# A change to a kernel

A Trainium2 kernel in raw Bass. Each change is traced through the code before it is run; then its result is given, and at the end why.

## The inputs

From the reference program:

~~~python
D_MODEL = 1024
BATCH = 1
SEQ = 512
DEPTH = 2
CHUNK = 64
Q_BLOCK = 128
EPS = 1e-6
NEG_INF = -1e30
MLA_HEADS = 8
QK_NOPE = 64
QK_ROPE = 32
V_HEAD = 64
Q_LORA = 256
KV_LORA = 128
ROPE_THETA = 10000.0
MLA_WIDTH = MLA_HEADS * V_HEAD
POOL_WINDOWS = (2, 4, 8, 16)
POOL_GROUPS = 4
POOL_GROUP_DIM = 64
POOL_WIDTH = POOL_GROUPS * POOL_GROUP_DIM
POOL_MAX_WIN = 16
SGU_BLOCK = 128
SGU_GROUPS = 4
SGU_GROUP_DIM = 64
SGU_WIDTH = SGU_GROUPS * SGU_GROUP_DIM
CONV_K = 3
CONV_WIDTH = 256
N_BRANCH = 4
D_FF = ((8 * D_MODEL + 3 * 256 - 1) // (3 * 256)) * 256
IN_SIZES = (Q_LORA, KV_LORA, QK_ROPE, POOL_WIDTH, SGU_WIDTH, SGU_WIDTH,
            CONV_WIDTH, CONV_WIDTH, CONV_WIDTH, N_BRANCH * D_MODEL)
IN_WIDTH = sum(IN_SIZES)
DEPTH_2 = 1
GRID_W = 64
CTX_LEN = 256
NA_HEADS = 8
NA_HEAD_DIM = 64
NA_WIN_ROWS = 8
NA_WIN_COLS = 16
GLA_HEADS = 4
GLA_DK = 64
GLA_DV = 128
GLA_GATE_RANK = 16
GLA_GATE_TAU = 16.0
GLA_LOG_ALPHA_MIN = -1.0
GLA_CHUNK = 64
N_MOD = 6
def setup_inputs(seed=0):
    out = dict(first_inputs(seed))
    for name, value in second_inputs(seed + 1).items():
        if name != "x":
            out[name + "_2"] = value
    return out
def setup_inputs(seed=0):
    import zlib
    import numpy as np
    out = dict(_drawn_inputs(seed))
    spreads = {}
    factors = {'g_cq': 7.263,
     'g_ckv': 4.575,
     'ctx_2': 5.787,
     'c_ctx_2': 3.493,
     'b_mod_2': 6.276,
     'norm1_g_2': 8.0,
     'norm2_g_2': 8.0,
     'na_q_norm_g_2': 8.0,
     'na_k_norm_g_2': 8.0,
     'na_rpb_2': 8.0,
     'gla_w_alpha_2': 6.223,
     'gla_b_alpha_2': 4.224,
     'gla_norm_g_2': 8.0,
     'w_branch_na_2': 2.981}
    for name, (base, spread) in spreads.items():
        noise = np.random.default_rng([zlib.crc32(name.encode()), seed]).standard_normal(out[name].shape)
        drawn = base * np.exp(spread * noise) if base else spread * noise
        out[name] = __import__('jax').numpy.asarray(drawn.astype(out[name].dtype))
    for name, factor in factors.items():
        out[name] = (out[name] * factor).astype(out[name].dtype)
    return out
~~~

## The kernel

This version passes the check below. Parts that the changes do not touch are left out, as marked.

~~~python
import numpy as np
import concourse.bass as bass
from concourse import mybir
from contextlib import ExitStack
F32 = mybir.dt.float32
F32R = mybir.dt.float32r
ALU = mybir.AluOpType
ACT = mybir.ActivationFunctionType
AXX = mybir.AxisListType.X
P, S, D, KT, TT = 128, 512, 1024, 8, 4
DEPTH, HEADS, FT, CTX = 2, 8, 22, 256
EPS = 1e-6
SCALE_MLA = (64 + 32) ** -0.5
BL = 140
B_CQ, B_KR, B_PIN, B_SU, B_SV, B_CVC, B_CVX, B_CVB = 0, 3, 5, 7, 9, 11, 13, 15
B_UQN, B_UQR, B_UKV, B_HEAD, B_BRA, B_OUT, B_FFN, B_DOWN = 17, 18, 19, 20, 52, 64, 72, 116
# ... lines 17 to 22 left out
BANK_USES = tuple(_t)
B2 = DEPTH * BL
# ... lines 25 to 31 stand in the diff
            ("kn3", 12), ("knc3", 12)]
EARLY_2 += [(n, 16) for n in ("vn0", "vn1", "vn2", "vn3", "vn4", "vn5")]
EARLY_2 += [(f"kb{j}", None) for j in range(6)]
# ... lines 35 to 59 left out
S_GLA, S_NAQ, S_NAK, S_BA, S_WA, N_SECOND = 1426, 1427, 1428, 1429, 1433, 1433 + 512
M_SHIFT1, M_GATE1, M_SHIFT2, M_SHIFT1C = (0, 0), (0, 8), (0, 16), (0, 24)
M_SCALE1, M_SCALE2, M_GATE2, M_SCALE1C = (1, 0), (1, 8), (1, 16), (1, 24)
G_PRE_MIX, G_CQ, G_CKV, POOL_SCALE, G_SGU, CONV_W, G_POST_MIX, G_PRE_FFN, G_POST_FFN = 0, 8, 10, 11, 13, 15, 21, 29, 37
W_POOL, W_SGU, B_SGU, N_PARAM = 45, 45 + 256, 45 + 256 + 512, 45 + 256 + 512 + 256
C_IDENT, C_ONES, C_ROPE, C_INV, C_WIN, C_EPS, C_MASKQ, C_MASKK, N_CONST = 0, 128, 256, 768, 800, 802, 803, 931, 1059
class Count:
    def __init__(self, sem):
        self.sem, self.base, self.n, self.outer = sem, 0, 0, []
    def inc(self, ins):
        ins.then_inc(self.sem, 1)
        self.n += 1
    def value(self):
        return self.base + self.n
    def enter(self, reg, per):
        self.outer.append((self.base, self.n, per))
        self.base, self.n = self.base + self.n + per * reg, 0
    def leave(self, rounds):
        base, n, per = self.outer.pop()
        assert self.n == per, (self.sem, self.n, per)
        self.base, self.n = base, n + per * rounds
def build(nc, io):
    NB = io["weights"].shape[0]
    ctx = ExitStack()
    with ctx:
# ... lines 85 to 89 left out
        def keep(name, shape, dt=F32):
            t = at(name, shape, top[0], dt)
            top[0] += (nbytes(shape) + 63) // 64 * 64
            return t
        resid = keep("resid", [P, KT, S])
        act_hi_at, act_lo_at = top[0], top[0] + KT * S * 4
        act_hi, act_lo = keep("act_hi", [P, KT, S], F32R), keep("act_lo", [P, KT, S], F32R)
        w_raw = keep("w_raw", [P, 2, 1024])
        w_hi, w_lo = keep("w_hi", [P, 2, 1024], F32R), keep("w_lo", [P, 2, 1024], F32R)
        tmp = keep("tmp", [P, 4, S])
        params_at = top[0]
        params = keep("params", [P, N_PARAM])
        const = keep("const", [P, N_CONST])
        spread = keep("spread", [P, 8, P])
        root, rroot = keep("root", [P, 8]), keep("rroot", [P, 8])
# ... lines 105 to 111 stand in the diff
        gain1, gain1_c, gain2 = keep("gain1", [P, 8]), keep("gain1_c", [P, 8]), keep("gain2", [P, 8])
        root_k, rroot_k = keep("root_k", [P, 48]), keep("rroot_k", [P, 48])
        root_q, rroot_q, q_scale = keep("root_q", [P, 32]), keep("rroot_q", [P, 32]), keep("q_scale", [P, 8, TT])
# ... lines 115 to 150 left out
        rows, rows_pos = region(phase)
        f_hi = at("f_hi", [P, FT, S], rows_pos[0], F32R)
        f_lo = at("f_lo", [P, FT, S], rows_pos[0] + FT * S * 4, F32R)
        y = at("y", [P, KT, S], act_hi_at)
# ... lines 155 to 162 stand in the diff
        ctx_tok = at("ctx_tok", [P, 2, D], second_at - 8 * KB)
# ... lines 164 to 169 left out
        hc_hi, hc_lo = lay("hc_hi", [P, KT, CTX], 46, F32R), lay("hc_lo", [P, KT, CTX], 54, F32R)
        ctx_n = lay("ctx_n", [P, KT, CTX], 62)
        la, cum = lay("la", [P, 4, 768], 70), lay("cum", [P, 4, 768], 82)
        ctx_sq = lay("ctx_sq", [P, KT, CTX], 70)
# ... lines 174 to 181 left out
        bias = lay("bias", [P, 2, 16, 64], 48)
# ... lines 183 to 195 left out
        ident, ones = const[:, C_IDENT:C_IDENT + P], const[:, C_ONES:C_ONES + P]
        rope = const[:, C_ROPE:C_ROPE + S]
        inv16 = const[:, C_INV:C_INV + 32].rearrange("p (c t) -> p c t", c=2)
        eps = const[:, C_EPS:C_EPS + 1]
# ... lines 200 to 202 left out
        def col(start, j):
            return params[:, start + j:start + j + 1]
        bank = [ctx.enter_context(nc.psum_tensor(f"bank{i}", [P, 512], F32)) for i in range(8)]
        def sem(name):
            return ctx.enter_context(nc.semaphore(name))
        const_loaded, params_loaded, x_loaded = sem("const_loaded"), sem("params_loaded"), sem("x_loaded")
        raw_loaded = [sem("raw_loaded0"), sem("raw_loaded1")]
# ... lines 210 to 217 stand in the diff
        pooled_ready, sv_root, vn_ready, conv_ready, small_done, sgu_ready, br_hi_ready, br_lo_ready, q_rope_ready, \
            k_rope_ready = (sem(n) for n in (
# ... lines 220 to 223 left out
        turned, turn_hi, mrg_ready, mrg_hi_ready, mrg_lo_ready = (sem(n) for n in (
            "turned", "turn_hi", "mrg_ready", "mrg_hi_ready", "mrg_lo_ready"))
        silu_done, f_hi_ready, f_lo_ready = sem("silu_done"), sem("f_hi_ready"), sem("f_lo_ready")
        k_nope_done, dve_step, out_ready, stored = sem("k_nope_done"), sem("dve_step"), sem("out_ready"), sem("stored")
        cs_loaded, cs_ready, mod_used, mod_summed, mods_done, mod_ready = (sem(n) for n in (
# ... lines 229 to 236 stand in the diff
                "exps_done", "kend_ready", "qk_ready"))
        k_rope_2, q_rope_2, k_root, k_spread, q_root, o_root, o_spread, att_ready, y_t, y_hi_ready, y_lo_ready = (
            sem(n) for n in ("k_rope_2", "q_rope_2", "k_root", "k_spread", "q_root", "o_root", "o_spread", "att_ready",
# ... lines 240 to 252 left out
        def use_2(stage, b, k, l):
            return FIRST_USE_2[stage][b] + k
        def use(stage, b, k, l):
            return BANK_USES[b] * l + FIRST_USE[stage][b] + k
# ... lines 257 to 305 left out
        def _(pe):
            mm = nc.tensor.matmul
            def product(out, slot, tile, a_hi, a_lo, start, stop):
                w = slice(tile * P, tile * P + P)
                mm(out, w_hi[:, slot, w], a_hi, start=start, stop=False)
                mm(out, w_hi[:, slot, w], a_lo, start=False, stop=False)
                return mm(out, w_lo[:, slot, w], a_hi, start=False, stop=stop)
            def product_tok(out, slot, cols, a_hi, a_lo, start, stop):
                mm(out, a_hi, w_hi[:, slot, cols], start=start, stop=False)
                mm(out, a_lo, w_hi[:, slot, cols], start=False, stop=False)
                return mm(out, a_hi, w_lo[:, slot, cols], start=False, stop=stop)
            def take(b):
# ... lines 318 to 352 stand in the diff
                        for part in range(3):
                            take(b0 + 2 * FT + 12 * i + 3 * m + part)
                            pe.wait_ge(f_lo_ready, f0 + 2 + (16 if part < 2 else FT))
                            for t in range(8 if part < 2 else FT - 16):
                                k = 8 * part + t
                                last = product(bank[m][:, :], (3 * m + part + odd) % 2, t, f_hi[:, k, :], f_lo[:, k, :],
                                               k == 0, k == FT - 1)
                            last.then_inc(blocks_done, 1)
# ... lines 361 to 396 left out
            for k in range(KT):
                if k >= 4:
                    pe.wait_ge(x_ready, k - 3)
                for tt in range(TT):
# ... lines 401 to 414 stand in the diff
                    for t in range(4):
                        last = product(out[:, :], (B_KR + half) % 2, t, act_hi[:, 4 * half + t, :],
# ... lines 417 to 483 left out
                with pe.Fori(0, HEADS // 2) as i:
                    for s in range(2):
# ... lines 486 to 519 left out
                        for qt in range(TT):
                            for kt in range(qt + 1):
                                at_t = (kt * TT - kt * (kt - 1) // 2 + qt - kt) * P
                                last = mm(bank[3][:, qt * 64:qt * 64 + 64], prob_t[:, at_t:at_t + P],
                                          v_tok[:, kt, 2 * i + s, :], start=(kt == 0), stop=(kt == qt))
# ... lines 525 to 557 stand in the diff
            def values(rel, name):
# ... lines 559 to 573 left out
            for j in range(4):
                out = take_bank(f"ctx{j}")
                for t in range(2):
                    for tt in range(2):
                        k = 2 * j + t
# ... lines 579 to 599 stand in the diff
            read_out(pe, "lr")
            read_out(pe, "lr_c")
# ... lines 602 to 733 left out
            with pe.Fori(0, 2) as i:
                for pr in range(2):
                    b0 = B2_NA + 6 * i + 3 * pr
                    slot = (B2_NA + 3 * pr) % 2
                    for s in range(2):
# ... lines 739 to 788 left out
                        na_values(2)
# ... lines 790 to 797 stand in the diff
            for k in range(KT):
# ... lines 799 to 805 left out
        def _(act):
# ... lines 807 to 816 stand in the diff
                    run(act_hi[:, k, :], tmp[:, k % 4, :], ACT.Copy).then_inc(hi_ready, 1)
            def ffn(b0, ordinal, f0):
                with act.Fori(0, FT // 2) as i:
                    for j in range(2):
                        act.wait_ge(blocks_done, b0 + 4 * i + 2 * j + 1)
# ... lines 822 to 834 stand in the diff
                    act.wait_ge(turned, 4 * l + f + 1)
                    run(at_hi[:, f, :], bank[f][:, :], ACT.Copy).then_inc(turn_hi, 1)
                with act.Fori(0, 2) as i:
                    for pr in range(2):
                        b0 = b_bra + 6 * i + 3 * pr
# ... lines 840 to 849 left out
            act.dma_start(cs[:, :, :], io["cs"]).then_inc(cs_loaded, 16)
# ... lines 851 to 860 stand in the diff
                    run(cq_raw[:, u, :], bank[u][:, :], ACT.Copy)
                    run(tmp[:, u, :], bank[u][:, :], ACT.Square).then_inc(bank_free[u], 1)
# ... lines 863 to 910 left out
                with act.Fori(0, HEADS // 2) as i:
                    for s in range(2):
# ... lines 913 to 921 left out
                        for qt in range(TT):
                            keys, at_p = (qt + 1) * P, qt * (qt + 1) // 2 * P
                            act.wait_ge(negmax_ready, 4 * h + qt + 1)
                            run(prob[:, at_p:at_p + keys], bank[4 + qt][:, 0:keys], ACT.Exp,
                                bias=negmax[:, qt:qt + 1], scale=SCALE_MLA,
# ... lines 927 to 929 left out
                        for kt, at_t in ((1, 512), (2, 896)):
                            act.wait_ge(prob_turned, 4 * h + kt + 1)
# ... lines 932 to 963 stand in the diff
                    run(act_hi[:, k, :], tmp[:, k % 4, :], ACT.Identity, bias=mod(shift, k)).then_inc(hi_ready, 1)
            apply_hi_mod(2 * DEPTH, M_SHIFT1)
# ... lines 966 to 1043 left out
            with act.Fori(0, 2) as i:
                for pr in range(2):
                    b0 = B2_NA + 6 * i + 3 * pr
                    for s in range(2):
# ... lines 1048 to 1075 left out
                        softmax(3)
                        turned_out(2)
# ... lines 1078 to 1086 stand in the diff
            act.dma_start(io["out"].rearrange("(t p) d -> p t d", p=P), x_tok[:, :, :]).then_inc(stored, 16)
            act.wait_ge(stored, 16)
        @block.vector
        def _(dve):
            step = Count(dve_step)
            v = nc.vector
# ... lines 1093 to 1107 stand in the diff
                    v.tensor_tensor(act_lo[:, k, :], tmp[:, k % 4, :], act_hi[:, k, :].bitcast(F32), ALU.subtract)\
                        .then_inc(lo_ready, 1)
# ... lines 1110 to 1116 stand in the diff
                low(KT - 1)
            def add_rows(gains, x0):
                for k in range(KT):
                    if k >= 4:
                        dve.wait_ge(x_ready, x0 + k - 3)
                    did(v.scalar_tensor_tensor(tmp[:, k % 4, :], y[:, k, :], col(gains, k), bank[6][:, :],
                                               ALU.mult, ALU.mult))
                    v.tensor_tensor(resid[:, k, :], resid[:, k, :], tmp[:, k % 4, :], ALU.add).then_inc(x_ready, 1)
            def ffn(b0, ordinal, f0):
                with dve.Fori(0, FT // 2) as i:
                    for j in range(2):
                        dve.wait_ge(blocks_done, b0 + 4 * i + 2 * j + 2)
                        dve.wait_ge(bank_free[2 * j], ordinal(2 * j) + i + 2)
                        dve.wait_ge(f_lo_ready, f0 + 2 * i + j + 1)
                        v.tensor_tensor(tmp[:, 2 + j, :], tmp[:, j, :], bank[2 * j + 1][:, :], ALU.mult)\
                            .then_inc(bank_free[2 * j + 1], 1)
                        dve.wait_ge(f_hi_ready, f0 + 2 * i + j + 1)
                        v.tensor_tensor(f_lo[:, 2 * i + j, :], tmp[:, 2 + j, :], f_hi[:, 2 * i + j, :].bitcast(F32),
                                        ALU.subtract).then_inc(f_lo_ready, 1)
            def merging(l, b_bra, which, at):
# ... lines 1137 to 1141 left out
                with dve.Fori(0, 2) as i:
                    for pr in range(2):
# ... lines 1144 to 1155 left out
                        for j in range(2):
                            m = 4 * i + 2 * pr + j
# ... lines 1158 to 1197 stand in the diff
                v.memset(credit[:, 14 + j:15 + j], 0.0).then_inc(na_pv, 1)
            for j in range(2):
                v.memset(negmax[:, j:j + 1], 0.0).then_inc(f_lo_ready, 1)
                v.memset(rinv[:, j:j + 1], 0.0).then_inc(mrg_lo_ready, 1)
            for k in range(KT):
                dve.wait_ge(x_turned, k + 1)
# ... lines 1204 to 1215 stand in the diff
                v.memset(pin[:, :, 0:16], 0.0)
                did(v.memset(cv_z[:, :, 0:2], 0.0))
                dve.wait_ge(blocks_done, BL * l + B_KR + 2)
# ... lines 1219 to 1303 left out
                with dve.Fori(0, HEADS // 2) as i:
# ... lines 1305 to 1308 left out
                    for s in range(2):
# ... lines 1310 to 1343 left out
                        v.tensor_tensor(o_tok[:, :, :].rearrange("p t (h d) -> p t h d", h=8)[:, :, m, :],
                                        bank[3][:, 0:256].rearrange("p (t d) -> p t d", t=TT),
                                        rinv[:, :].unsqueeze(2).to_broadcast([P, TT, 64]), ALU.mult)\
# ... lines 1347 to 1384 stand in the diff
                    v.scalar_tensor_tensor(act_lo[:, k, :], tmp[:, k % 4, :], mod(shift, k),
                                           act_hi[:, k, :].bitcast(F32), ALU.add, ALU.subtract).then_inc(lo_ready, 1)
# ... lines 1387 to 1401 stand in the diff
                v.scalar_tensor_tensor(hc_lo[:, k, :], ctx_n[:, k, :], mod(M_SHIFT1C, k),
                                       hc_hi[:, k, :].bitcast(F32), ALU.add, ALU.subtract).then_inc(ctx_lo, 1)
# ... lines 1404 to 1584 left out
            def add_gated(b0, per, group, stage):
                for m in range(KT):
                    dve.wait_ge(blocks_done, b0 + per * (m + 1))
                    v.scalar_tensor_tensor(resid[:, m, :], bank[m % 4][:, :], mod(group, m), resid[:, m, :],
                                           ALU.mult, ALU.add).then_inc(bank_free[m % 4], 1)
# ... lines 1590 to 1596 stand in the diff
            for k in range(KT):
# ... lines 1598 to 1604 stand in the diff
    return w.reshape(k // P, P, m // P, P).transpose(2, 1, 0, 3).reshape(m // P, P, k)
# ... lines 1606 to 1647 left out
    q_na, k_na, v_na, q_g, k_g, v_g, og, lr, m_a, m_b = np.split(w, np.cumsum(sizes)[:-1], axis=1)
    swap = (np.arange(256).reshape(8, 2, 16)[:, ::-1]).reshape(-1)
    lr = np.concatenate([lr, np.zeros((D, P - 32), np.float32)], 1)
# ... lines 1651 to 1660 left out
def mod_order():
    return [8 * g + m for g in (0, 2, 3, 1, 4, 5) for m in range(8)]
# ... lines 1663 to 1723 left out
        rows = slice(64 * (g % 2), 64 * (g % 2) + 64)
# ... lines 1725 to 1730 left out
def kernel(**inputs):
# ... lines 1732 to 1734 left out
    arrays = {
        "x": a["x"][0],
        "weights": np.concatenate([b for l in range(DEPTH) for b in layer_blocks(a, l)] + second_blocks(a)),
        "params": np.stack([layer_params(a, l) for l in range(DEPTH)]),
# ... lines 1739 to 1745 stand in the diff
    arrays = {k: np.ascontiguousarray(v) for k, v in arrays.items()}
    assert arrays["weights"].shape[0] == B2 + N_EARLY + 100
    nc = bacc.Bacc("TRN2", target_bir_lowering=False, num_devices=1)
    io = {k: nc.dram_tensor(k, v.shape, F32, kind="ExternalInput").ap() for k, v in arrays.items()}
    io["out"] = nc.dram_tensor("out", (S, D), F32, kind="ExternalOutput").ap()
# ... lines 1751 to 1753 left out
~~~

## The check

Each version is built for the chip and then run in the instruction-level simulator with its race detector on. The run must end, and the outputs must be finite and agree with the reference within bounds. A version can fail by a data race, a semaphore race, a deadlock, NaN or inf, wrong values, a read of memory that it has not written, or a refusal by the build. The simulator fills memory that was never written with NaN and refuses most reads of bytes that still belong to an earlier tile.

## Change 1, to the kernel above

~~~diff
--- before.py
+++ after.py
@@ -25,7 +25,7 @@
 N_EARLY = 29
 B2_NA, B2_BRA, B2_OUT, B2_FFN = B2 + N_EARLY, B2 + N_EARLY + 12, B2 + N_EARLY + 24, B2 + N_EARLY + 32
 EARLY_2 = [(f"ctx{j}", None) for j in range(4)]
-EARLY_2 += [("lr", 0), ("lr_c", 0), ("kg0", 1), ("kgc0", 1), ("kg1", 2), ("kgc1", 2), ("kgs0", 3), ("kgs1", 4)]
+EARLY_2 += [("lr", 0), ("kg0", 1), ("lr_c", 0), ("kgc0", 1), ("kg1", 2), ("kgc1", 2), ("kgs0", 3), ("kgs1", 4)]
 EARLY_2 += [(n, None) for n in ("z0", "z1", "z2", "z3", "zc0", "zc1")]
 EARLY_2 += [(n, 8) for n in ("vg0", "vg1", "vg2", "vg3", "vg4", "vg5")]
 EARLY_2 += [("kn0", 9), ("knc0", 9), ("kn1", 10), ("knc1", 10), ("kss", None), ("kn2", 11), ("knc2", 11),
@@ -105,7 +105,7 @@
         root_c, rroot_c = keep("root_c", [P, 8]), keep("rroot_c", [P, 8])
         ss_v, root_v, rroot_v = keep("ss_v", [P, 4]), keep("root_v", [P, 4]), keep("rroot_v", [P, 4])
         mx, negmax, rowsum, rinv = (keep(n, [P, 4]) for n in ("mx", "negmax", "rowsum", "rinv"))
-        credit = keep("credit", [P, 16])
+        credit = keep("credit", [P, 32])
         one = keep("one", [P, 8])
         cs = keep("cs", [P, 2, 8])
         mod_sb = keep("mod_sb", [P, DEPTH, 32])
@@ -155,8 +155,11 @@
         mod_acc = at("mod_acc", [P, 32, P], act_lo_at)
         high, _ = region(rows_pos[0] + 2 * FT * S * 4)
         mod_raw = high("mod_raw", [P, 2, 1024])
-        sq = rows("sq", [P, KT, S])
+        root_row, rstd_row = rows("root_row", [P, S]), rows("rstd_row", [P, S])
+        root_row_c, rstd_row_c = rows("root_row_c", [P, CTX]), rows("rstd_row_c", [P, CTX])
         x_tok = rows("x_tok", [P, TT, D])
+        squares = [spread[:, 4 * j:4 * j + 4, :].rearrange("p j c -> p (j c)") for j in range(2)]
+        sum_sq = tmp[:, 2, :]
         KB = 1024
         second_at = (nc.sbuf_usable_end - N_SECOND * 4) // 64 * 64
         second = at("second", [P, N_SECOND], second_at)
@@ -210,8 +213,9 @@
         hi_split, blocks_split, blocks_done = sem("hi_split"), sem("blocks_split"), sem("blocks_done")
         bank_free = [sem(f"bank_free{b}") for b in range(8)]
         x_turned, x_ready = sem("x_turned"), sem("x_ready")
-        sq_ready, ss_done, root_done, spread_done, bc_done = (sem(n) for n in (
-            "sq_ready", "ss_done", "root_done", "spread_done", "bc_done"))
+        y_sq, y_sum, ss_done, root_done, spread_done, bc_done = (sem(n) for n in (
+            "y_sq", "y_sum", "ss_done", "root_done", "spread_done", "bc_done"))
+        x_sq, x_summed, x_root = sem("x_sq"), sem("x_summed"), sem("x_root")
         t_ready, hi_ready, lo_ready = sem("t_ready"), sem("hi_ready"), sem("lo_ready")
         cq_ss, cq_root, cq_spread, cq_bc, cqn_t, cqn_hi, cqn_lo = (sem(n) for n in (
             "cq_ss", "cq_root", "cq_spread", "cq_bc", "cqn_t", "cqn_hi", "cqn_lo"))
@@ -229,8 +233,7 @@
             "cs_loaded", "cs_ready", "mod_used", "mod_summed", "mods_done", "mod_ready"))
         mod_loaded = [sem("mod_loaded0"), sem("mod_loaded1")]
         ctx_loaded, second_loaded, part_done = sem("ctx_loaded"), sem("second_loaded"), sem("part_done")
-        ctx_ss, ctx_root, ctx_spread, ctx_bc, ctx_t, ctx_hi, ctx_lo = (sem(n) for n in (
-            "ctx_ss", "ctx_root", "ctx_spread", "ctx_bc", "ctx_t", "ctx_hi", "ctx_lo"))
+        ctx_ss, ctx_root, ctx_t, ctx_hi, ctx_lo = (sem(n) for n in ("ctx_ss", "ctx_root", "ctx_t", "ctx_hi", "ctx_lo"))
         neg_ready, exp_ready, ln_ready, totals_ready, decay_ready, exps_ready, exp_step, exps_done, kend_ready, \
             qk_ready = (sem(n) for n in (
                 "neg_ready", "exp_ready", "ln_ready", "totals_ready", "decay_ready", "exps_ready", "exp_step",
@@ -318,35 +321,50 @@
                 pe.wait_ge(blocks_split, b + 3)
             def free(b, n):
                 pe.wait_ge(bank_free[b], n + 1)
-            def norm_sums(n):
-                pe.wait_ge(sq_ready, 2 * n + 2)
+            def y_norm_sums(n):
+                pe.wait_ge(y_sum, 8 * n + 8 + 2)
                 for tt in range(TT):
-                    for k in range(KT):
-                        last = mm(bank[7][:, tt:tt + 1], sq[:, k, tt * P:tt * P + P], ones[:, 0:1],
-                                  start=(k == 0), stop=(k == KT - 1))
+                    last = mm(bank[7][:, tt:tt + 1], sum_sq[:, tt * P:tt * P + P], ones[:, 0:1], start=True, stop=True)
                 last.then_inc(ss_done, 1)
-            def norm_spread(n):
+            def y_norm_spread(n):
                 pe.wait_ge(spread_done, n + 1)
                 for tt in range(TT):
                     last = mm(bank[6][:, tt * P:tt * P + P], spread[:, tt, :], ident, start=True, stop=True)
                 last.then_inc(bc_done, 1)
-            def norm(n):
-                norm_sums(n)
-                norm_spread(n)
-            def full(out, slot, wait_lo=None):
+            def x_norm_sums(n, between=None):
                 for k in range(KT):
-                    if wait_lo is not None:
-                        pe.wait_ge(lo_ready, wait_lo + k + 1)
+                    pe.wait_ge(x_sq, 8 * n + k + 1)
+                    mm(bank[7][:, :], ones, squares[k % 2], start=(k == 0), stop=(k == KT - 1)).then_inc(x_summed, 1)
+                    if between is not None:
+                        between(k)
+            def full(out, slot):
+                for k in range(KT):
                     last = product(out, slot, k, act_hi[:, k, :], act_lo[:, k, :], k == 0, k == KT - 1)
                 last.then_inc(blocks_done, 1)
-            def ffn(b0, lo_need, ordinal, down_ordinal, f0, odd=0):
-                with pe.Fori(0, FT // 2) as i:
-                    for j in range(4):
+            def first_two(b, outs, lo0, slot, signal=True):
+                take(b)
+                take(b + 1)
+                lasts = [None, None]
+                for k in range(KT):
+                    pe.wait_ge(lo_ready, lo0 + k + 1)
+                    for j in range(2):
+                        lasts[j] = product(outs[j], (slot + j) % 2, k, act_hi[:, k, :], act_lo[:, k, :], k == 0,
+                                           k == KT - 1)
+                if signal:
+                    for last in lasts:
+                        last.then_inc(blocks_done, 1)
+            def ffn(b0, lo0, ordinal, down_ordinal, f0, odd=0):
+                def pairs(i, js):
+                    for j in js:
                         take(b0 + 4 * i + j)
                         free(j, ordinal(j) + i)
-                        if j == 0:
-                            pe.wait_ge(lo_ready, lo_need)
                         full(bank[j][:, :], (j + odd) % 2)
+                for j in range(2):
+                    free(j, ordinal(j))
+                first_two(b0, [bank[0][:, :], bank[1][:, :]], lo0, odd)
+                pairs(0, (2, 3))
+                with pe.Fori(1, FT // 2) as i:
+                    pairs(i, range(4))
                 with pe.Fori(0, 2) as i:
                     for m in range(4):
                         free(m, down_ordinal(m) + i)
@@ -401,14 +419,15 @@
                     last = nc.tensor.transpose(bank[4 + k % 4][:, tt * P:tt * P + P], x_tok[:, tt, k * P:k * P + P],
                                                ident)
                 last.then_inc(x_turned, 1)
+            pe.wait_ge(x_ready, KT)
+            x_norm_sums(0)
             with pe.Fori(0, DEPTH) as l:
-                norm(4 * l)
                 def early_bank(u):
                     free(u % 4, use("early", u % 4, u // 4, l))
                     return bank[u % 4]
-                for u in range(3):
-                    take(BL * l + B_CQ + u)
-                    full(early_bank(u)[:, :], (B_CQ + u) % 2, 16 * l if u == 0 else None)
+                first_two(BL * l + B_CQ, [early_bank(u)[:, :] for u in range(2)], 16 * l, B_CQ)
+                take(BL * l + B_CQ + 2)
+                full(early_bank(2)[:, :], (B_CQ + 2) % 2)
                 out = early_bank(3)
                 for half in range(2):
                     take(BL * l + B_KR + half)
@@ -525,33 +544,39 @@
                         last.then_inc(pv_done, 1)
                 merging(l, BL * l + B_BRA, use, merge_1)
                 w_out(l, BL * l + B_OUT, use, merge_1)
-                norm(4 * l + 1)
-                norm(4 * l + 2)
-                ffn(BL * l + B_FFN, 16 * l + 16, lambda b: use("ffn", b, 0, l), lambda b: use("down", b, 0, l), FT * l)
-                norm_sums(4 * l + 3)
+                y_norm_sums(2 * l)
+                y_norm_spread(2 * l)
+                x_norm_sums(2 * l + 1)
+                ffn(BL * l + B_FFN, 16 * l + 8, lambda b: use("ffn", b, 0, l), lambda b: use("down", b, 0, l), FT * l)
+                y_norm_sums(2 * l + 1)
+                def mod_sums(j0, n):
+                    for j in range(j0, j0 + n):
+                        last = mm(bank[5][:, j:j + 1], mod_acc[:, j, :], ones[:, 0:1], start=True, stop=True)
+                    return last
                 pe.wait_ge(mod_summed, 32 * l + 32)
-                for j in range(32):
-                    last = mm(bank[5][:, j:j + 1], mod_acc[:, j, :], ones[:, 0:1], start=True, stop=True)
-                last.then_inc(mods_done, 1)
-                norm_spread(4 * l + 3)
+                mod_sums(0, 6)
+                y_norm_spread(2 * l + 1)
+                mod_sums(6, 2)
+                x_norm_sums(2 * l + 2, lambda k: mod_sums(8 + 2 * k, 2) if k < KT - 1 else None)
+                mod_sums(22, 10).then_inc(mods_done, 1)
             def take_bank(name):
                 free(BANK_OF[name], USE_OF[name])
                 return bank[BANK_OF[name]]
             def part(ins):
                 ins.then_inc(part_done, 1)
+            def context(name_c, slot, lo=False):
+                out = take_bank(name_c)
+                for k in range(KT):
+                    if lo:
+                        pe.wait_ge(ctx_lo, k + 1)
+                    last = product(out[:, 0:CTX], slot, k, hc_hi[:, k, :], hc_lo[:, k, :], k == 0, k == KT - 1)
+                last.then_inc(blocks_done, 1)
             def both(rel, name, name_c, slot):
                 take(B2 + rel)
                 out = take_bank(name)
                 for k in range(KT):
-                    if rel == 0:
-                        pe.wait_ge(lo_ready, 16 * DEPTH + k + 1)
                     product(out[:, :], slot, k, act_hi[:, k, :], act_lo[:, k, :], k == 0, k == KT - 1)
-                out = take_bank(name_c)
-                for k in range(KT):
-                    if rel == 0:
-                        pe.wait_ge(ctx_lo, k + 1)
-                    last = product(out[:, 0:CTX], slot, k, hc_hi[:, k, :], hc_lo[:, k, :], k == 0, k == KT - 1)
-                last.then_inc(blocks_done, 1)
+                context(name_c, slot)
             def latents(rel, name):
                 take(B2 + rel)
                 full(take_bank(name)[:, :], (B2 + rel) % 2)
@@ -579,21 +604,14 @@
                         last = nc.tensor.transpose(out[:, t * CTX + tt * P:t * CTX + tt * P + P],
                                                    ctx_tok[:, tt, k * P:k * P + P], ident)
                 part(last)
-            norm_sums(4 * DEPTH)
             for j in range(4):
                 read_out(pe, f"ctx{j}")
-            for tt in range(2):
-                for k in range(KT):
-                    last = mm(bank[4][:, tt:tt + 1], ctx_sq[:, k, tt * P:tt * P + P], ones[:, 0:1],
-                              start=(k == 0), stop=(k == KT - 1))
+            for k in range(KT):
+                last = mm(bank[5][:, 0:CTX], ones, ctx_sq[:, k, :], start=(k == 0), stop=(k == KT - 1))
             last.then_inc(ctx_ss, 1)
-            norm_spread(4 * DEPTH)
-            pe.wait_ge(ctx_spread, 1)
-            for tt in range(2):
-                last = mm(bank[5][:, tt * P:tt * P + P], spread[:, 4 + tt, :], ident, start=True, stop=True)
-            last.then_inc(ctx_bc, 1)
-            both(0, "lr", "lr_c", 0)
-            both(1, "kg0", "kgc0", 1)
+            first_two(B2, [take_bank("lr")[:, :], take_bank("kg0")[:, :]], 16 * DEPTH, 0, False)
+            context("lr_c", 0, True)
+            context("kgc0", 1)
             both(2, "kg1", "kgc1", 0)
             latents(3, "kgs0")
             latents(4, "kgs1")
@@ -790,8 +808,8 @@
                         na_values(3)
             merging(DEPTH, B2_BRA, use_2, merge_2, B2_BRA % 2)
             w_out(DEPTH, B2_OUT, use_2, merge_2, B2_OUT % 2)
-            norm(4 * DEPTH + 1)
-            ffn(B2_FFN, 16 * DEPTH + 16, lambda b: use_2("ffn", b, 0, 0), lambda b: use_2("down", b, 0, 0), FT * DEPTH,
+            x_norm_sums(2 * DEPTH + 1)
+            ffn(B2_FFN, 16 * DEPTH + 8, lambda b: use_2("ffn", b, 0, 0), lambda b: use_2("down", b, 0, 0), FT * DEPTH,
                 B2_FFN % 2)
             for b in range(4):
                 pe.wait_ge(bank_free[b], use_2("down", b, 0, 0) + 3)
@@ -807,10 +825,24 @@
             run = nc.scalar.activation
             def evacuated(u, l):
                 act.wait_ge(bank_free[u % 4], use("early", u % 4, u // 4, l) + 2)
-            def norm(n, src):
-                run(sq[:, 0:4, :], src[:, 0:4, :], ACT.Square).then_inc(sq_ready, 1)
+            def rows_out(n, b0, per):
+                with act.Fori(0, 2) as i:
+                    for m in range(4):
+                        act.wait_ge(blocks_done, b0 + per * (4 * i + m + 1))
+                        act.wait_ge(y_sum, 8 * n + 4 * i + m + 1)
+                        run(squares[m % 2], bank[m][:, :], ACT.Square).then_inc(y_sq, 1)
+                        run(y[:, 4 * i + m, :], bank[m][:, :], ACT.Copy).then_inc(bank_free[m], 1)
+            def y_norm(n):
                 act.wait_ge(ss_done, n + 1)
                 run(root[:, 0:4], bank[7][:, 0:4], ACT.Sqrt, bias=eps, scale=1.0 / D).then_inc(root_done, 1)
+            def x_squares(n, updated):
+                for k in range(KT):
+                    updated(k)
+                    act.wait_ge(x_summed, 8 * n + k + 1)
+                    run(squares[k % 2], resid[:, k, :], ACT.Square).then_inc(x_sq, 1)
+            def x_norm(n):
+                act.wait_ge(x_summed, 8 * n + 8 + 2)
+                run(root_row[:, :], bank[7][:, :], ACT.Sqrt, bias=eps, scale=1.0 / D).then_inc(x_root, 1)
             def apply_hi(a):
                 for k in range(KT):
                     act.wait_ge(t_ready, 8 * a + k + 1)
@@ -822,13 +854,6 @@
                         run(tmp[:, j, :], bank[2 * j][:, :], ACT.Silu).then_inc(bank_free[2 * j], 1)
                         act.wait_ge(bank_free[2 * j + 1], ordinal(2 * j + 1) + i + 2)
                         run(f_hi[:, 2 * i + j, :], tmp[:, 2 + j, :], ACT.Copy).then_inc(f_hi_ready, 1)
-            def down(b0, down_ordinal):
-                with act.Fori(0, 2) as i:
-                    for m in range(4):
-                        act.wait_ge(blocks_done, b0 + 2 * FT + 12 * i + 3 * m + 3)
-                        run(y[:, 4 * i + m, :], bank[m][:, :], ACT.Copy).then_inc(bank_free[m], 1)
-                for m in range(4):
-                    act.wait_ge(bank_free[m], down_ordinal(m) + 3)
             def merging(l, b_bra, which, at):
                 at_hi, _, gates, _, m_hi, _, _ = at
                 for f in range(4):
@@ -851,10 +876,11 @@
             act.wait_ge(const_loaded, 16)
             act.wait_ge(cs_loaded, 16)
             run(cs[:, :, :], cs[:, :, :], ACT.Silu).then_inc(cs_ready, 1)
+            x_squares(0, lambda k: act.wait_ge(x_ready, k + 1))
+            x_norm(0)
             with act.Fori(0, DEPTH) as l:
                 act.wait_ge(x_ready, 16 * l + 8)
                 act.dma_start(params[:, :], io["params"][l]).then_inc(params_loaded, 16)
-                norm(4 * l, resid)
                 apply_hi(2 * l)
                 for u in range(3):
                     act.wait_ge(blocks_done, BL * l + B_CQ + u + 1)
@@ -932,32 +958,25 @@
                             run(prob_t[:, at_t:at_t + (TT - kt) * P], bank[4 + kt][:, 0:(TT - kt) * P],
                                 ACT.Copy).then_inc(prob_t_ready, 1)
                 merging(l, BL * l + B_BRA, use, merge_1)
-                with act.Fori(0, 2) as i:
-                    for m in range(4):
-                        act.wait_ge(blocks_done, BL * l + B_OUT + 4 * i + m + 1)
-                        run(y[:, 4 * i + m, :], bank[m][:, :], ACT.Copy).then_inc(bank_free[m], 1)
-                for m in range(4):
-                    act.wait_ge(bank_free[m], use("out", m, 0, l) + 3)
-                norm(4 * l + 1, y)
-                act.wait_ge(x_ready, 16 * l + 16)
-                norm(4 * l + 2, resid)
+                rows_out(2 * l, BL * l + B_OUT, 1)
+                y_norm(2 * l)
+                x_squares(2 * l + 1, lambda k: act.wait_ge(x_ready, 16 * l + 8 + k + 1))
+                x_norm(2 * l + 1)
                 apply_hi(2 * l + 1)
                 ffn(BL * l + B_FFN, lambda b: use("ffn", b, 0, l), FT * l)
-                down(BL * l + B_FFN, lambda b: use("down", b, 0, l))
-                norm(4 * l + 3, y)
+                rows_out(2 * l + 1, BL * l + B_DOWN, 3)
+                y_norm(2 * l + 1)
+                x_squares(2 * l + 2, lambda k: act.wait_ge(x_ready, 16 * l + 16 + k + 1))
+                x_norm(2 * l + 2)
             def out_of(name, dst, func=ACT.Copy, cols=S, part=slice(0, P), at_col=0, **kw):
                 run(dst, bank[BANK_OF[name]][part, at_col:at_col + cols], func, **kw).then_inc(bank_free[BANK_OF[name]], 1)
-            act.wait_ge(x_ready, 16 * DEPTH + 8)
-            run(sq[:, 0:4, :], resid[:, 0:4, :], ACT.Square).then_inc(sq_ready, 1)
             for j in range(4):
                 ready(act, f"ctx{j}")
                 run(ctx_sq[:, 2 * j:2 * j + 2, :].rearrange("p k t -> p (k t)"), bank[BANK_OF[f"ctx{j}"]][:, :],
                     ACT.Square)
                 out_of(f"ctx{j}", ctx_n[:, 2 * j:2 * j + 2, :].rearrange("p k t -> p (k t)"))
-            act.wait_ge(ss_done, 4 * DEPTH + 1)
-            run(root[:, 0:4], bank[7][:, 0:4], ACT.Sqrt, bias=eps, scale=1.0 / D).then_inc(root_done, 1)
             act.wait_ge(ctx_ss, 1)
-            run(root_c[:, 0:2], bank[4][:, 0:2], ACT.Sqrt, bias=eps, scale=1.0 / D).then_inc(ctx_root, 1)
+            run(root_row_c[:, :], bank[5][:, 0:CTX], ACT.Sqrt, bias=eps, scale=1.0 / D).then_inc(ctx_root, 1)
             def apply_hi_mod(a, shift):
                 for k in range(KT):
                     act.wait_ge(t_ready, 8 * a + k + 1)
@@ -1078,9 +1097,8 @@
                         turned_out(3)
             act.wait_ge(bias_loaded[0], 16 * 5)
             merging(DEPTH, B2_BRA, use_2, merge_2)
-            for m in range(4):
-                act.wait_ge(bank_free[m], use_2("out", m, 0, 0) + 3)
-            norm(4 * DEPTH + 1, resid)
+            x_squares(2 * DEPTH + 1, lambda k: act.wait_ge(bank_free[k % 4], use_2("out", k % 4, k // 4, 0) + 2))
+            x_norm(2 * DEPTH + 1)
             apply_hi_mod(2 * DEPTH + 1, M_SHIFT2)
             ffn(B2_FFN, lambda b: use_2("ffn", b, 0, 0), FT * DEPTH)
             act.wait_ge(out_ready, 8)
@@ -1093,15 +1111,30 @@
             def did(ins):
                 step.inc(ins)
                 dve.wait_ge(step.sem, step.value())
-            def norm_in(n, src):
-                v.tensor_tensor(sq[:, 4:8, :], src[:, 4:8, :], src[:, 4:8, :], ALU.mult).then_inc(sq_ready, 1)
+            def y_squares(n, each=None):
+                step.inc(v.memset(sum_sq, 0.0))
+                cleared = step.value()
+                with dve.Fori(0, 2) as i:
+                    if each is not None:
+                        step.enter(i, MOD_STEPS)
+                    for m in range(4):
+                        if each is not None:
+                            each(i, m)
+                        dve.wait_ge(step.sem, cleared)
+                        dve.wait_ge(y_sq, 8 * n + 4 * i + m + 1)
+                        dve.wait_ge(y_sum, 8 * n + 4 * i + m + 2)
+                        v.tensor_tensor(sum_sq, sum_sq, squares[m % 2], ALU.add).then_inc(y_sum, 1)
+                    if each is not None:
+                        step.leave(2)
+            def y_norm(n):
                 dve.wait_ge(root_done, n + 1)
                 did(v.reciprocal(rroot[:, 0:4], root[:, 0:4]))
                 v.tensor_copy(spread[:, 0:4, :], rroot[:, 0:4].unsqueeze(2).to_broadcast([P, 4, P]))\
                     .then_inc(spread_done, 1)
-            def norm(n, src):
-                norm_in(n, src)
                 dve.wait_ge(bc_done, n + 1)
+            def x_norm(n):
+                dve.wait_ge(x_root, n + 1)
+                did(v.reciprocal(rstd_row[:, :], root_row[:, :]))
             def apply(a, gains):
                 def low(k):
                     dve.wait_ge(hi_ready, 8 * a + k + 1)
@@ -1110,7 +1143,7 @@
                 for k in range(KT):
                     if k >= 4:
                         dve.wait_ge(lo_ready, 8 * a + k - 3)
-                    v.scalar_tensor_tensor(tmp[:, k % 4, :], resid[:, k, :], col(gains, k), bank[6][:, :],
+                    v.scalar_tensor_tensor(tmp[:, k % 4, :], resid[:, k, :], col(gains, k), rstd_row[:, :],
                                            ALU.mult, ALU.mult).then_inc(t_ready, 1)
                     if k >= 1:
                         low(k - 1)
@@ -1158,40 +1191,30 @@
                             dve.wait_ge(mrg_hi_ready, 8 * l + m + 1)
                             v.tensor_tensor(m_lo[:, m, :], tmp[:, 2 + j, :], m_hi[:, m, :].bitcast(F32),
                                             ALU.subtract).then_inc(mrg_lo_ready, 1)
-            def modulation(l):
-                def products(n, j, who, at_p, used):
+            def modulation(l, i, m):
+                prod = tmp[:, 0:2, :].rearrange("p a (b c) -> p (a b) c", c=P)
+                summed = 32 * l + 16 * i + 4 * m
+                for g in range(3):
+                    n, j = 24 * l + 12 * i + 3 * m + g, (3 * m + g) % 2
                     raw = mod_raw[:, j, :].rearrange("p (k c) -> p k c", k=KT)
-                    prod = tmp[:, at_p:at_p + 2, :].rearrange("p a (b c) -> p (a b) c", c=P)
-                    ins = v.tensor_tensor(prod, raw, cs[:, who, :].unsqueeze(2).to_broadcast([P, KT, P]), ALU.mult)
-                    if used:
-                        ins.then_inc(mod_used, 1)
-                        dve.wait_ge(mod_used, n + 3)
-                    else:
-                        did(ins)
-                    return prod.rearrange("p k c -> p c k")
-                with dve.Fori(0, 4) as i:
-                    step.enter(i, 2)
-                    for j in range(2):
-                        n, summed = 24 * l + 2 * i + j, 32 * l + 4 * i + 2 * j
-                        dve.wait_ge(mod_loaded[j], 192 * l + 16 * i + 16)
-                        prod = products(n, j, 0, 0, False)
-                        v.tensor_reduce(mod_acc[:, 2 * i + j, :], prod, AXX, ALU.add).then_inc(mod_summed, 1)
-                        prod = products(n, j, 1, 2, True)
-                        dve.wait_ge(mod_summed, summed + 1)
-                        v.tensor_reduce(mod_acc[:, 24 + 2 * i + j, :], prod, AXX, ALU.add).then_inc(mod_summed, 1)
-                        dve.wait_ge(mod_summed, summed + 2)
-                    step.leave(4)
-                with dve.Fori(4, 12) as i:
-                    for j in range(2):
-                        n, summed = 24 * l + 2 * i + j, 32 * l + 8 + 2 * i + j
-                        dve.wait_ge(mod_loaded[j], 192 * l + 16 * i + 16)
-                        prod = products(n, j, 0, 2 * j, True)
-                        v.tensor_reduce(mod_acc[:, 2 * i + j, :], prod, AXX, ALU.add).then_inc(mod_summed, 1)
-                        dve.wait_ge(mod_summed, summed + 1)
+                    dve.wait_ge(mod_loaded[j], 192 * l + 96 * i + 16 * ((3 * m + g) // 2) + 16)
+                    for who in range(2 if g == 0 else 1):
+                        ins = v.tensor_tensor(prod, raw, cs[:, who, :].unsqueeze(2).to_broadcast([P, KT, P]), ALU.mult)
+                        if g == 0 and who == 0:
+                            did(ins)
+                        else:
+                            ins.then_inc(mod_used, 1)
+                            dve.wait_ge(mod_used, n + 3)
+                        to = 8 * g + 4 * i + m if who == 0 else 24 + 4 * i + m
+                        v.tensor_reduce(mod_acc[:, to, :], prod.rearrange("p k c -> p c k"), AXX, ALU.add)\
+                            .then_inc(mod_summed, 1)
+                        dve.wait_ge(mod_summed, summed + (who + 1 if g == 0 else g + 2))
             for b in range(8):
                 v.memset(credit[:, b:b + 1], 0.0).then_inc(bank_free[b], 1)
             v.memset(mx[:, :], 0.0).then_inc(acc_ready, 1)
             for j in range(2):
+                v.memset(credit[:, 16 + j:17 + j], 0.0).then_inc(y_sum, 1)
+                v.memset(credit[:, 18 + j:19 + j], 0.0).then_inc(x_summed, 1)
                 v.memset(credit[:, 8 + j:9 + j], 0.0).then_inc(mod_used, 1)
                 v.memset(credit[:, 10 + j:11 + j], 0.0).then_inc(na_turned, 1)
                 v.memset(credit[:, 12 + j:13 + j], 0.0).then_inc(na_prob_t_ready, 1)
@@ -1204,12 +1227,12 @@
                 v.tensor_copy(resid[:, k, :], bank[4 + k % 4][:, :]).then_inc(x_ready, 1)
             dve.wait_ge(x_ready, 8)
             dve.wait_ge(cs_ready, 1)
+            x_norm(0)
             with dve.Fori(0, DEPTH) as l:
                 step.enter(l, PER_LAYER)
                 dve.wait_ge(x_ready, 16 * l + 8)
                 def evacuated(u):
                     dve.wait_ge(bank_free[u % 4], use("early", u % 4, u // 4, l) + 2)
-                norm(4 * l, resid)
                 dve.wait_ge(params_loaded, 16 * l + 16)
                 apply(2 * l, G_PRE_MIX)
                 did(v.memset(w_sgu[64:128, :, 0:64], 0.0))
@@ -1347,38 +1370,35 @@
                             .then_inc(bank_free[3], 1)
                     step.leave(HEADS // 2)
                 merging(l, BL * l + B_BRA, use, merge_1)
+                dve.wait_ge(mrg_lo_ready, 8 * l + 8 + 2)
+                y_squares(2 * l)
                 for m in range(4):
                     dve.wait_ge(bank_free[m], use("out", m, 0, l) + 3)
-                norm(4 * l + 1, y)
+                y_norm(2 * l)
                 add_rows(G_POST_MIX, 16 * l + 8)
-                dve.wait_ge(x_ready, 16 * l + 16)
-                norm(4 * l + 2, resid)
+                x_norm(2 * l + 1)
                 apply(2 * l + 1, G_PRE_FFN)
                 ffn(BL * l + B_FFN, lambda b: use("ffn", b, 0, l), FT * l)
-                modulation(l)
+                dve.wait_ge(f_lo_ready, FT * l + FT + 2)
+                y_squares(2 * l + 1, lambda i, m: modulation(l, i, m))
                 for m in range(4):
                     dve.wait_ge(bank_free[m], use("down", m, 0, l) + 3)
-                norm_in(4 * l + 3, y)
+                y_norm(2 * l + 1)
+                add_rows(G_POST_FFN, 16 * l + 16)
+                x_norm(2 * l + 2)
                 dve.wait_ge(mods_done, l + 1)
                 v.tensor_copy(mod_sb[:, l, :], bank[5][:, 0:32]).then_inc(mod_ready, 1)
-                dve.wait_ge(bc_done, 4 * l + 4)
-                add_rows(G_POST_FFN, 16 * l + 16)
                 step.leave(DEPTH)
             def out_of(name, dst, other, op=ALU.mult):
                 v.tensor_tensor(dst, bank[BANK_OF[name]][:, :], other, op).then_inc(bank_free[BANK_OF[name]], 1)
             dve.wait_ge(x_ready, 16 * DEPTH + 8)
             dve.wait_ge(mod_ready, DEPTH)
             dve.wait_ge(second_loaded, 16)
-            norm_in(4 * DEPTH, resid)
-            dve.wait_ge(ctx_root, 1)
-            did(v.reciprocal(rroot_c[:, 0:2], root_c[:, 0:2]))
-            v.tensor_copy(spread[:, 4:6, :], rroot_c[:, 0:2].unsqueeze(2).to_broadcast([P, 2, P])).then_inc(ctx_spread, 1)
             did(v.tensor_tensor(mod_sb[:, :, :].rearrange("p l j -> p (l j)"),
                                 mod_sb[:, :, :].rearrange("p l j -> p (l j)"), sec(S_BM, 64), ALU.add))
             v.scalar_tensor_tensor(gain1[:, :], mod(M_SCALE1, 0, 8), 1.0, sec(S_N1, 8), ALU.add, ALU.mult)
             v.scalar_tensor_tensor(gain1_c[:, :], mod(M_SCALE1C, 0, 8), 1.0, sec(S_N1, 8), ALU.add, ALU.mult)
             did(v.scalar_tensor_tensor(gain2[:, :], mod(M_SCALE2, 0, 8), 1.0, sec(S_N2, 8), ALU.add, ALU.mult))
-            dve.wait_ge(bc_done, 4 * DEPTH + 1)
             def apply_mod(a, gain, shift):
                 def low(k):
                     dve.wait_ge(hi_ready, 8 * a + k + 1)
@@ -1387,15 +1407,16 @@
                 for k in range(KT):
                     if k >= 4:
                         dve.wait_ge(lo_ready, 8 * a + k - 3)
-                    v.scalar_tensor_tensor(tmp[:, k % 4, :], resid[:, k, :], gain[:, k:k + 1], bank[6][:, :],
+                    v.scalar_tensor_tensor(tmp[:, k % 4, :], resid[:, k, :], gain[:, k:k + 1], rstd_row[:, :],
                                            ALU.mult, ALU.mult).then_inc(t_ready, 1)
                     if k >= 1:
                         low(k - 1)
                 low(KT - 1)
             apply_mod(2 * DEPTH, gain1, M_SHIFT1)
-            dve.wait_ge(ctx_bc, 1)
+            dve.wait_ge(ctx_root, 1)
+            did(v.reciprocal(rstd_row_c[:, :], root_row_c[:, :]))
             for k in range(KT):
-                v.scalar_tensor_tensor(ctx_n[:, k, :], ctx_n[:, k, :], gain1_c[:, k:k + 1], bank[5][:, 0:CTX],
+                v.scalar_tensor_tensor(ctx_n[:, k, :], ctx_n[:, k, :], gain1_c[:, k:k + 1], rstd_row_c[:, :],
                                        ALU.mult, ALU.mult).then_inc(ctx_t, 1)
             for k in range(KT):
                 dve.wait_ge(ctx_hi, k + 1)
@@ -1590,7 +1611,7 @@
                 for b in range(4):
                     dve.wait_ge(bank_free[b], use_2(stage, b, 0, 0) + 3)
             add_gated(B2_OUT, 1, M_GATE1, "out")
-            norm(4 * DEPTH + 1, resid)
+            x_norm(2 * DEPTH + 1)
             apply_mod(2 * DEPTH + 1, gain2, M_SHIFT2)
             ffn(B2_FFN, lambda b: use_2("ffn", b, 0, 0), FT * DEPTH)
             add_gated(B2_FFN + 2 * FT, 3, M_GATE2, "down")
@@ -1598,7 +1619,8 @@
                 dve.wait_ge(x_turned, 8 + k + 1)
                 v.tensor_copy(x_tok[:, :, k * P:k * P + P], bank[4 + k % 4][:, :].rearrange("p (t c) -> p t c", t=TT))\
                     .then_inc(out_ready, 1)
-PER_LAYER = 101
+PER_LAYER = 103
+MOD_STEPS = 4
 NA_STEPS = 40
 def m_blocks(w):
     k, m = w.shape
@@ -1739,7 +1761,8 @@
         "const": constants(),
         "ctx": a["ctx_2"][0],
         "cs": np.stack([columns(a["c_2"][0]), columns(a["c_ctx_2"])], 1),
-        "mods": m_blocks(a["w_mod_2"][0])[mod_order()],
+        "mods": m_blocks(a["w_mod_2"][0])[[mod_order()[24 * l + 8 * g + m] for l in range(2) for m in range(8)
+                                           for g in range(3)]],
         "second": second_params(a),
         "bias": bias_rows(a["na_rpb_2"][0]),
     }
~~~

### Trace

1. Inventory, in diff order.
- EARLY_2: `kg0` now precedes `lr_c`. `credit` grows to 32 columns.
- `sq` goes. `root_row`, `rstd_row` and their `_c` forms come. `squares` alias `spread`, `sum_sq` aliases `tmp[:, 2, :]`.
- Semaphores `y_sq`, `y_sum`, `x_sq`, `x_summed`, `x_root` come; `sq_ready`, `ctx_spread`, `ctx_bc` go.
- PE: split y and x norms (banks 6, 7), `first_two`, peeled `ffn`, modulation sums in bank 5 between x sums. `norm_sums(4 * DEPTH)` goes, and the context sum moves from bank 4 to bank 5.
- ACT: `rows_out`, `x_squares`, row-wise square root.
- DVE: `y_squares` with modulation inside, `x_norm`, the `mod_sb` copy moved behind `add_rows` and `x_norm`, `PER_LAYER` 103, `MOD_STEPS` 4.
- Host: `mods` reordered.

2. Step count. Removed per layer: four norm reciprocals and eight modulation steps. Added: two `y_norm`, two `x_norm`, two memsets and 2 x 4 modulation steps. The change is +2, so 101 becomes 103. One trip of `i` has four `did` calls, one per m, matching `MOD_STEPS = 4`.

3. Modulation numbers. `n = 24l + 12i + 3m + g`: first 0, middle (i=0, m=2, g=1) 7, last 23. Slot `(3m+g)%2` equals n's parity, as 12i is even. Loads per slot are 6 per i, so 96i + 16*((3m+g)//2) + 16 ends at 192, which is 12 loads of 16. `mod_used` rises once per n. `mod_summed` rises 4 per m: 32 per layer. The host order (l, m, g) picks `mod_order()[24l+8g+m]`, the column `8g + 4i + m` names. This agrees.

4. y sums. Two credits. ACT at k waits `y_sum >= 8n+k+1`: k=0 holds, k=2 needs 3, one add done, so slot 0 is free. DVE waits `8n+k+2`, the previous add. PE waits `8n+10`, all eight. Does `memset(sum_sq)` hit live readers of tmp? It follows `mrg_lo_ready` 8l+10 or `f_lo_ready` FT*l+FT+2, each after the ACT copy of its tmp. Modulation products stay in tmp 0:2. Closed.

5. x sums. ACT at k waits `x_summed >= 8n+k+1` with two credits: k=2 needs one matmul done. `x_norm` waits 8n+10. `squares` overlay `spread`: PE reads it in `y_norm_spread`, signals `bc_done`, DVE waits for that before `add_rows`, and ACT waits for `x_ready`. Bank 7: `x_norm_sums(0)` follows `x_ready >= 8`, the last evacuation. Later rounds follow the ACT read through `x_sq`; ACT's queue is FIFO.

6. `root_row` and `rstd_row` lie at `rows_pos[0]`, over f_hi[0] and f_hi[1] (2 KiB each). ACT writes f_hi only after `blocks_done`, which needs all eight `lo_ready`, hence all reads of `rstd_row`. The next root comes after the down products. The four rows use 6 KiB where `sq` used 16.

7. `first_two`: `take(b)`, `take(b+1)` use both weight slots, and neither split needs a product of b. Increments come in block order. For B2, `signal=False` leaves the increments to `context`, one each. The peeled `ffn` trip has frees at ordinal+0, then the loop from 1. No cycle found.

8. Bank 5 in the layer: mod columns 0..5, 6..7, then 8+2k for k=0..6 (8..21), then 22..31. All 32 are written once, each a complete product with start and stop, so clearing written-bits does no harm. `.then_inc(mods_done, 1)` is on the last.

9. Who reads bank 5, and when? DVE: `add_rows(G_POST_FFN, ...)`, `x_norm(2 * l + 2)`, `dve.wait_ge(mods_done, l + 1)`, then `v.tensor_copy(mod_sb[:, l, :], bank[5][:, 0:32]).then_inc(mod_ready, 1)`. For l=0, the next PE writes wait for `lo_ready`, which DVE raises after this copy. Closed for l=0. `act_lo`, over `mod_acc`, is written after `mods_done` too.

10. For l=1 the loop ends. What is PE's next write to bank 5? After `mods_done` reaches 2, PE takes the ctx banks, transposes, does `read_out(pe, f"ctx{j}")`, then `mm(bank[5][:, 0:CTX], ones, ctx_sq[:, k, :], ...)`. Before the change PE first ran `norm_sums(4 * DEPTH)`, whose `sq_ready` included a DVE increment issued after the copy. That wait is gone. Also the copy stood before `add_rows`, so even `x_ready` covered it; it no longer does.

11. Does another chain order them? `read_out` concerns the reads of ctx banks by ACT's `out_of`. ACT arrives there after `x_squares(4, ...)` and `x_norm(4)`, whose waits are `x_ready` up to 40 and `x_summed`. Both precede the copy: `x_ready` is raised in `add_rows`, and DVE's `x_norm` needs `x_root` from that very ACT instruction. ACT's remaining wait is `ready(act, "ctx0")` and so on, on PE's own transposes. PE's later `lo_ready` wait comes after the bank 5 write, and `mod_ready` is awaited by DVE only in the printed lines. The few lines near the ctx loop are left out; ctx banks could not be 5 in the passing code, because those transposes already ran before the `sq_ready` wait, so `take_bank` there does not cover the copy.

12. So the DVE read of bank 5 columns 0:32 and the PE write of columns 0:256 are unordered. The Trainium skill's PSUM page says a TensorE write and a VectorE read of one bank and quadrant must be guarded by semaphore. Eight ACT instructions usually delay PE, but time is not an order.

13. The tail: `ctx_root` reads bank 5 on ACT before `apply_hi_mod` raises `hi_ready`, so later `lr` and `kg0` writes follow it. The final `x_squares(5)` waits `bank_free` +2 per round, in line with `add_gated`.

14. Weighing: counts, slots and indices hold. The one open place is bank 5 between the last layer's `mod_sb` copy and the context sum, where the moved copy and the removed wait together leave no semaphore path. Values would probably come out right by timing, but the race detector should report it. The forecast is a data race on PSUM bank 5.

Verdict before the run: it fails with a data race (chance of passing: 21 in 100).

### Result

The version failed with a data race.

~~~text
PsumBankConflict: PSUM bank conflict (core 0): PE WRITE(bank5) and the earlier DVE READ(bank5) both use PSUM bank 5, partitions 0-31, and nothing orders them: the earlier instruction is DVE instruction #940 and engine PE is only synchronized with DVE instructions through #938.
Prior Instruction I-8672 : DVE TensorCopy out=[dt.float32@mod_sb_73_set:R[DVE_tmp_8677][[64, 128], [1, 32]]] in=[dt.float32@bank5_set:[[512, 128], [1, 32]]]  update:S[mod_ready]++1
Current Instruction I-2686 :  PE Matmult wait:S[bank_free3]>=78 out=[dt.float32@bank5_set:[[512, 128], [1, 256]]] in=[dt.float32@ctx_sq_136_set:[[2048, 128], [1, 256]], dt.float32@const_57_set+128:[[1059, 128], [1, 128]]] start_tensor_calc=True stop_tensor_calc=False tile_size=(128, 128) tile_position=(0, 0) 
~~~

## Trying a fix

Steps 10 to 12 found this. DVE #940 is the moved `mod_sb` copy; PE I-2686 is the first `ctx_sq` sum. PE's `bank_free3 >= 78` orders no DVE read of bank 5. The repair makes PE wait for that copy's own signal, `mod_ready`.

~~~diff
--- before.py
+++ after.py
@@ -607,4 +607,5 @@
             for j in range(4):
                 read_out(pe, f"ctx{j}")
+            pe.wait_ge(mod_ready, DEPTH)
             for k in range(KT):
                 last = mm(bank[5][:, 0:CTX], ones, ctx_sq[:, k, :], start=(k == 0), stop=(k == KT - 1))
~~~

`mod_ready` rises once per layer with the copy, so the value `DEPTH` means that both reads of bank 5 are complete. The copy needs only `mods_done` and the last row norm, whose PE work is issued earlier, so no cycle arises. No step count or memory changes. The remaining risk is a second fault behind this one, in the new bank order or in the overlays whose neighbours are left out. Chance of passing: 80 in 100.

The patched version passed the check.

The run confirms that the patch cures the fault and that the check finds nothing behind it; the patched version was not run on a chip. It adds the one order that was missing, once, outside the layer loop, and keeps the whole change. It gives up the chance that the context sum on PE runs beside DVE's last `x_norm`; running beside the `mod_sb` copy was the fault. The sentence above that `bank_free3 >= 78` orders no DVE read of bank 5 is too wide: layer 0's copy was already ordered before the sum (step 9), and only the last layer's copy, #940, was not. No other printed place needs the same wait.

## Why change 1 failed

The deciding rule is the race detector's, and the Trainium skill's PSUM page agrees: a TensorE write and a VectorE access in one bank and quadrant need a semaphore between them. Before the change the context sum wrote bank 4, and PE's next printed write to bank 5 came after its `sq_ready` wait in `norm_sums(4 * DEPTH)` and after `pe.wait_ge(ctx_spread, 1)`; each of these waits included a DVE increment issued after the copy. The change puts the sum in bank 5, removes both waits and moves the copy behind the last `x_ready` increment. A chip is exposed too: overlap raises `PSUM_COLLISION`, and an early sum would overwrite the modulation sums.

The trace in hindsight. The forecast was right. Steps 10 and 11 decided it, and step 12 joined them to the rule. Recounted: 14 steps added against 12 removed gives 103; the modulation sums write bank 5 columns 0 to 31 once each per layer; `x_ready` reaches 40. Step 11 rested on an inference about the left-out bank table of the ctx tiles, and step 12's remark on eight ACT instructions delaying PE is a timing guess. The first result settles that nothing in the left-out lines orders the two accesses. The patched version settles that a wait for `mod_ready` is enough, and that the check finds no fault in the step counts, the `squares` overlay and the interleaved modulation sums.

To carry over. When a handshake is removed, a PSUM evacuation is moved later on its queue, or a TensorE write is moved to another bank, list the later TensorE writes to that bank and find for each a semaphore increment, made by the evacuation or ordered after it, that the write's wait chain includes.
